# A change to a kernel

A Trainium2 kernel in Tile. Each change is traced through the code before it is run; then its result is given, and at the end why.

## The inputs

From the reference program:

~~~python
D_MODEL = 1024
BATCH = 1
SEQ = 256
DEPTH = 2
PLE_DIM = 256
D_FF = 2752
M_HEADS = 4
M_HEAD_DIM = 256
M_WIDTH = M_HEADS * M_HEAD_DIM
M_CHUNK = 64
CONV_K = 4
A_Q_HEADS = 16
A_KV_HEADS = 4
A_HEAD_DIM = 64
A_GROUP = A_Q_HEADS // A_KV_HEADS
A_WIDTH = A_Q_HEADS * A_HEAD_DIM
A_KV_WIDTH = A_KV_HEADS * A_HEAD_DIM
WINDOW = 128
A_BLOCK = 128
EPS = 1e-6
N_IN = 4 * M_WIDTH + 2 * M_HEADS + A_WIDTH + 2 * A_KV_WIDTH + 2 * D_MODEL
D_MIX = D_MODEL
A_DIM = D_MIX // 4
A_GROUPS = 4
A_CHUNK = 128
B_HEAD_DIM = 128
B_DIM = D_MIX // 2
B_HEADS = B_DIM // B_HEAD_DIM
B_CONV = 4
B_CHUNK = 64
C_HEAD_DIM = 64
C_DIM = D_MIX - A_DIM - B_DIM
C_HEADS = C_DIM // C_HEAD_DIM
C_CONFIGS = ((128, 1), (512, 4), (2048, 16))
C_QBLOCK = 128
ROPE_THETA = 10000.0
IN_SIZES = (A_DIM, A_DIM, 3 * B_DIM, B_DIM, B_HEADS, B_HEADS, C_DIM, C_DIM, C_DIM)
D_IN = sum(IN_SIZES)
D_FF_2 = ((8 * D_MODEL // 3 + 127) // 128) * 128
N_EXPERTS = 8
TOP_K = 2
N_DENSE = (DEPTH + 1) // 2
def setup_inputs(seed=0):
    out = dict(first_inputs(seed))
    for name, value in second_inputs(seed + 1).items():
        if name != "x":
            out[name + "_2"] = value
    return out
def setup_inputs(seed=0):
    import zlib
    import numpy as np
    out = dict(_drawn_inputs(seed))
    spreads = {}
    factors = {'ffn1_norm': 2.697,
     'm_conv_b': 8.0,
     'm_igate_b': 46.714,
     'm_out_norm': 3.387,
     'a_q_norm': 8.0,
     'a_k_norm': 6.312,
     'a_sinks': 31.293,
     'ple_norm': 4.234,
     'a_ln_g_2': 26.464,
     'a_ln_b_2': 25.271,
     'a_bs_2': 22.019,
     'b_norm_g_2': 7.558}
    for name, (base, spread) in spreads.items():
        noise = np.random.default_rng([zlib.crc32(name.encode()), seed]).standard_normal(out[name].shape)
        drawn = base * np.exp(spread * noise) if base else spread * noise
        out[name] = __import__('jax').numpy.asarray(drawn.astype(out[name].dtype))
    for name, factor in factors.items():
        out[name] = (out[name] * factor).astype(out[name].dtype)
    return out
~~~

## The kernel

This version passes the check below. Parts that the changes do not touch are left out, as marked.

~~~python
from contextlib import ExitStack
import ml_dtypes
import numpy as np
import concourse.bass as bass
import concourse.tile as tile
from concourse import mybir
F32 = mybir.dt.float32
F32R = mybir.dt.float32r
BF16 = mybir.dt.bfloat16
I32 = mybir.dt.int32
AF = mybir.ActivationFunctionType
ALU = mybir.AluOpType
AX = mybir.AxisListType
D = 1024
T = 256
KD = D // 128
DEPTH = 2
FF1 = 2752
FF2 = 2816
EPS = 1e-6
NPIECE = 39
NROW = 6
NRAW = 4
NSPLIT = 6
LAG = 2
MIX1 = "vtvtotot"
def n_tiles(n):
    out, c = [], 0
    while n - c >= 1024 or n - c in (512, 768):
        out.append((c, 512))
        c += 512
    r = n - c
    if r > 512:
        a = (r // 2 + 127) // 128 * 128
        out += [(c, a), (c + a, r - a)]
    elif r:
        out.append((c, r))
    return out
def k_tiles(k):
    return [(c, min(128, k - c)) for c in range(0, k, 128)]
def group(s):
    return 4 if s > 256 else 8
def lay_cols(w, tiles=None):
    k, n = w.shape
    parts = []
    for c, s in tiles or n_tiles(n):
        gr = group(s)
        for g in range(0, k // 128, gr):
            m = min(gr, k // 128 - g)
            b = w[g * 128:(g + m) * 128, c:c + s].reshape(m, 128, s)
            parts.append(b.transpose(1, 0, 2).reshape(-1))
    return np.concatenate(parts)
def lay_rows(w):
    k, n = w.shape
    parts = []
    kt = k_tiles(k)
    for i in range(0, len(kt), 2):
        pair = kt[i:i + 2]
        if len(pair) == 2 and pair[1][1] == 128:
            b = w[pair[0][0]:pair[0][0] + 256].reshape(2, 128, n).transpose(1, 0, 2)
            parts.append(b.reshape(-1))
        else:
            for c, s in pair:
                parts.append(w[c:c + s].reshape(-1))
    return np.concatenate(parts)
class FT:
    def __init__(self, K, name, wide=False):
        self.K, self.name, self.wide, self.p = K, name, wide, {}
    def piece(self, i, b, t):
        key = (i, b // 2) if self.wide else (i, b // 4, t)
        if key not in self.p:
            for j in range(2):
                self.p[(j,) + key[1:]] = self.K.piece([128, 2, T] if self.wide else [128, 4, 128], F32R, self.name)
        return self.p[key]
    def blocks(self, i, b, m, t, w=128):
        p = self.piece(i, b, t)
        if self.wide:
            return p[:w, b % 2:b % 2 + m, t * 128:(t + 1) * 128]
        return p[:w, b % 4:b % 4 + m]
    def per(self):
        return 2 if self.wide else 4
    def stat(self, b, t, w=128):
        return tuple(self.blocks(i, b, 1, t, w).rearrange("p k t -> p (k t)") for i in range(2))
    def mov(self, b):
        return tuple(self.piece(i, b, 0)[:, b % 2] for i in range(2))
class Kernel:
    def __init__(self, tc, A, ctx):
        self.tc, self.nc, self.A = tc, tc.nc, A
        nc = self.nc
        pool = lambda name, bufs=1, **k: ctx.enter_context(tc.tile_pool(name=name, bufs=bufs, **k))
        self.cst = pool("cst")
        self.wp = pool("wp")
        self.sm = pool("sm")
        self.act = pool("act")
        self.pm = pool("pm", space=bass.MemoryType.PSUM)
        self.h = self.cst.tile([128, 2, D], F32, name="h")
        self.clock, self.tasks, self.count, self.depth = 0.0, [], 0, 0
    def spawn(self, gen, delay=0.0):
        self.count += 1
        t = [self.clock + delay, self.count, gen, False]
        self.tasks.append(t)
        return t
    def advance(self, t):
        self.depth += 1
        try:
            t[0] = self.clock + next(t[2])
        except StopIteration:
            t[3] = True
            self.tasks.remove(t)
        self.depth -= 1
    def step(self):
        while True:
            ready = [t for t in self.tasks if t[0] <= self.clock]
            if not ready:
                return
            self.advance(min(ready, key=lambda t: t[1]))
    def join(self, *ts):
        while not all(t[3] for t in ts):
            self.step()
            rest = [t for t in ts if not t[3]]
            if rest:
                self.clock = max(self.clock, min(t[0] for t in self.tasks))
    def mm(self, out, lhsT, rhs, start=True, stop=True):
        n = 1
        for d in out.shape[1:]:
            n *= d
        self.clock += max(n, 256) / 2400.0 if lhsT.dtype == F32R else max(n, 128) / 600.0
        return self.nc.tensor.matmul(out, lhsT, rhs, start=start, stop=stop)
    def tr(self, out, src):
        self.clock += 0.11
        return self.nc.tensor.transpose(out, src, self.ident)
    def load_consts(self):
        nc = self.nc
        self.ident = self.const("c_ident", 128)
        self.mhalf = self.cst.tile([128, 32], F32, name="mhalf")
        nc.vector.memset(self.mhalf, -0.5)
        warm = self.small([128, 1], "warm")
        nc.scalar.activation(warm, self.mhalf[:, 0:1], AF.Tanh)
    def load_consts_1(self):
        nc = self.nc
        self.identb = self.cst.tile([128, 128], BF16, name="identb")
        nc.vector.tensor_copy(self.identb, self.ident)
        self.le = self.const("c_le", 128)
        self.gt = self.const("c_gt", 128)
        self.band = self.const("c_band", 256, BF16)
        self.neg = self.band[:, 128:]
        self.ones = self.cst.tile([128, 128], F32, name="ones")
        nc.vector.memset(self.ones, 1.0)
        self.kz = [self.cst.tile([128, 2, T], F32, name=f"kz{j}") for j in range(4)]
        for p in self.kz:
            for c in range(2):
                nc.gpsimd.memset(p[64 - 64 * c:128 - 64 * c, c], 0.0)
    def load_consts_2(self):
        self.cos = self.const("c_cos", 128).rearrange("p (t d) -> p t d", t=2)
        self.sin = self.const("c_sin", 128).rearrange("p (t d) -> p t d", t=2)
        self.dmask = self.const("c_dmask", 256, BF16)
        self.dnum = self.const("c_dnum", 256, BF16)
        self.lev = self.const("c_lev", 128, BF16)
        self.levT = self.const("c_levT", 7 * 128, BF16).rearrange("p (l s) -> p l s", s=128)
        self.iota = self.const("c_iota", 256)
        self.before = self.const("c_before", 64, BF16).rearrange("p (e j) -> p e j", j=8)
    def const(self, name, n, dt=F32):
        t = self.cst.tile([128, n], dt, name=name)
        self.nc.scalar.dma_start(t, self.A[name])
        return t
    def piece(self, shape, dt=F32, name="pc"):
        return self.act.tile(shape, dt, tag="pc", name=name, bufs=NPIECE)
    def row(self, shape):
        return self.act.tile(shape, F32, tag="row", name="row", bufs=NROW)
    def t1(self, shape, name="t1", dt=F32):
        return self.act.tile(shape, dt, tag="t1", name=name, bufs=6)
    def small(self, shape, tag, bufs=1, dt=F32):
        return self.sm.tile(shape, dt, tag=tag, name=tag, bufs=bufs)
    def ps(self):
        tag = "pw" if self.depth else "ps"
        return self.pm.tile([128, 512], F32, tag=tag, name=tag, bufs=4)
    def bcast_row(self, src, n, tag=None, eng=None):
        out = []
        for c in range(0, n, 512):
            m = min(512, n - c)
            t = self.row([128, m]) if tag is None else self.small([128, m], tag)
            (eng or self.nc.scalar).dma_start(t, bass.AP(tensor=src.tensor, offset=src.offset + c, ap=[[0, 128], [1, m]]))
            out.append(t)
        return out if tag is None else out[0]
    def chunk(self, src, off, p, m, s):
        nc = self.nc
        f = m * s
        raw = self.wp.tile([128, 2048], F32, tag="raw", name="raw", bufs=NRAW)
        nc.sync.dma_start(raw[:p, :f], bass.AP(tensor=src.tensor, offset=src.offset + off, ap=[[f, p], [1, f]]))
        out = []
        step = max(1, 1024 // s)
        for j in range(0, m, step):
            n = min(step, m - j)
            wh = self.wp.tile([128, 1024], F32R, tag="wh", name="wh", bufs=NSPLIT)
            wl = self.wp.tile([128, 1024], F32R, tag="wl", name="wl", bufs=NSPLIT)
            r = raw[:p, j * s:(j + n) * s]
            nc.scalar.activation(wh[:p, :n * s], r, AF.Copy)
            nc.vector.tensor_tensor(wl[:p, :n * s], r, wh[:p, :n * s].bitcast(F32), op=ALU.subtract)
            out += [(wh[:p, i * s:(i + 1) * s], wl[:p, i * s:(i + 1) * s]) for i in range(n)]
        return out
    def chunks_cols(self, src, off, k, tiles):
        for i, (c, s) in enumerate(tiles):
            gr = group(s)
            for g in range(0, k // 128, gr):
                m = min(gr, k // 128 - g)
                w = self.chunk(src, off, 128, m, s)
                off += 128 * m * s
                yield i, [(g + j,) + w[j] for j in range(m)]
    def chunks_rows(self, src, off, k, n):
        kt = k_tiles(k)
        for i in range(0, len(kt), 2):
            pair = kt[i:i + 2]
            if len(pair) == 2 and pair[1][1] == 128:
                w = self.chunk(src, off, 128, 2, n)
                off += 256 * n
                yield [(i + j, 128) + w[j] for j in range(2)]
            else:
                for j, (c, s) in enumerate(pair):
                    w = self.chunk(src, off, s, 1, n)
                    off += s * n
                    yield [(i + j, s) + w[0]]
    def mm3(self, ps, a, b, start, stop):
        self.mm(ps, a[0], b[0], start, False)
        self.mm(ps, a[0], b[1], False, False)
        self.mm(ps, a[1], b[0], False, stop)
    def rstd(self, out, var):
        n = 1
        for s in out.shape[1:]:
            n *= s
        e = self.mhalf[:, :n]
        if len(out.shape) == 3:
            e = e.rearrange("p (a b) -> p a b", b=out.shape[2])
        self.nc.gpsimd.tensor_tensor(out, var, e, op=ALU.pow)
    def split(self, dst, b0, m, t, ps, last=128):
        nc = self.nc
        b = b0
        while b < b0 + m:
            n = min(dst.per() - b % dst.per(), b0 + m - b)
            w = 128
            if last != 128 and b + n == b0 + m:
                if n > 1:
                    n -= 1
                else:
                    w = last
            hi, lo = dst.blocks(0, b, n, t, w), dst.blocks(1, b, n, t, w)
            p3 = ps[:w, (b - b0) * 128:(b - b0 + n) * 128].rearrange("p (k t) -> p k t", t=128)
            nc.scalar.activation(hi, p3, AF.Copy)
            nc.vector.tensor_tensor(lo, p3, hi.bitcast(F32), op=ALU.subtract)
            b += n
    def to_T(self, src, n, dst, b0, t, last=128):
        ps = self.ps()
        for j in range(n):
            w = last if j == n - 1 else 128
            self.tr(ps[:w, j * 128:(j + 1) * 128], src[:, j * 128:j * 128 + w])
        self.split(dst, b0, n, t, ps, last)
    def norm_prep(self, gain, wide=False, eng=None):
        nc = self.nc
        gb = self.bcast_row(gain, D, eng=eng)
        x = FT(self, "x", wide)
        def chain(t):
            ss = self.small([128, 2], "ss", 4)
            junk = self.piece([128, D], BF16, "junk")
            nc.scalar.activation(junk, self.h[:, t], AF.Square, accum_out=ss[:, 0:1])
            nc.vector.tensor_scalar(ss[:, 0:1], ss[:, 0:1], 1.0 / D, EPS, op0=ALU.mult, op1=ALU.add)
            self.rstd(ss[:, 1:2], ss[:, 0:1])
            xn = []
            for c in range(2):
                xn.append(self.piece([128, 512], F32, "xn"))
                nc.vector.scalar_tensor_tensor(xn[c], self.h[:, t, c * 512:(c + 1) * 512], ss[:, 1:2], gb[c], op0=ALU.mult, op1=ALU.mult)
            yield 1.5
            for c in range(2):
                self.to_T(xn[c], 4, x, 4 * c, t)
                yield 0.0
            yield 1.0
        return self.prep(x, chain)
    def raw_prep(self, wide=False):
        x = FT(self, "x", wide)
        def chain(t):
            yield 1.0
            for c in range(2):
                self.to_T(self.h[:, t, c * 512:(c + 1) * 512], 4, x, 4 * c, t)
                yield 0.0
            yield 1.0
        return self.prep(x, chain)
    def prep(self, x, chain):
        x.chain, x.task = chain, {}
        return x
    def go(self, x, t, delay=0.0):
        if x is not None:
            x.task[t] = self.spawn(x.chain(t), delay)
    def need(self, x, *ts):
        for t in ts:
            if t in getattr(x, "task", {}):
                self.join(x.task[t])
    def stream(self, chunks, n, use):
        pend = []
        for i, ch in enumerate(chunks):
            use(0, ch)
            self.step()
            pend.append(ch)
            while len(pend) > (LAG if i < LAG or i >= n - LAG else 1):
                use(1, pend.pop(0))
                self.step()
        for ch in pend:
            use(1, ch)
            self.step()
    def proj(self, x, src, off, k, tiles, evac):
        nk = k // 128
        ps = {}
        def use(t, c):
            i, ch = c
            s = tiles[i][1]
            self.need(x, t)
            if ch[0][0] == 0:
                ps[i, t] = self.ps()
            for kk, wh, wl in ch:
                self.mm3(ps[i, t][:, :s], x.stat(kk, t), (wh, wl), kk == 0, kk == nk - 1)
            if ch[-1][0] == nk - 1:
                evac(i, t, ps.pop((i, t))[:, :s])
        self.stream(self.chunks_cols(src, off, k, tiles), sum((nk + group(s) - 1) // group(s) for c, s in tiles), use)
    def proj_T(self, x, src, off, k, tiles, evac):
        self.need(x, 0, 1)
        for i, ch in self.chunks_cols(src, off, k, tiles):
            ps = self.ps()
            s = tiles[i][1]
            for c in range(0, s, 128):
                w = min(128, s - c)
                for kk, wh, wl in ch:
                    self.mm3(ps[:w, 2 * c:2 * c + T], (wh[:, c:c + w], wl[:, c:c + w]), x.mov(kk), kk == 0, kk == k // 128 - 1)
            evac(i, ps)
            self.step()
    def rows_proj(self, x, src, k, evac):
        nb = (k + 127) // 128
        ps = {}
        def use(t, ch):
            self.need(x, t)
            for kk, p, wh, wl in ch:
                if kk == 0:
                    ps[t] = [self.ps() for n in range(2)]
                if ("blk", kk, t) in getattr(x, "task", {}):
                    self.join(x.task["blk", kk, t])
                for n in range(2):
                    self.mm3(ps[t][n], x.stat(kk, t, p), (wh[:, n * 512:(n + 1) * 512], wl[:, n * 512:(n + 1) * 512]),
                             kk == 0, kk == nb - 1)
            if ch[-1][0] == nb - 1:
                evac(t, ps.pop(t))
        self.stream(self.chunks_rows(src, 0, k, D), (nb + 1) // 2 + (1 if k % 128 else 0), use)
    def ffn(self, x, gate, down, ff, evac_down):
        nc = self.nc
        tiles = n_tiles(ff)
# ... lines 351 to 353 left out
        def chain(g, n, b, t, last):
            yield 1.2
            self.to_T(g, n, hT, b, t, last=last)
            yield 1.0
# ... lines 358 to 374 left out
    def add_h(self, scale, nxt):
        def ev(t, ps):
            for n in range(2):
                hs = self.h[:, t, n * 512:(n + 1) * 512]
                self.nc.vector.scalar_tensor_tensor(hs, ps[n], scale, hs, op0=ALU.mult, op1=ALU.add)
            self.go(nxt, t, 1.0)
        return ev
    def conv_silu2(self, out, ps, w, b):
        nc = self.nc
        y = self.t1([128, T], "cy")
        if b is None:
            nc.scalar.activation(y, ps, AF.Copy, scale=w[:, 3:4])
        else:
            nc.scalar.activation(y, ps, AF.Identity, scale=w[:, 3:4], bias=b)
# ... lines 389 to 409 left out
    def row_scale(self, ss, shape, scale, eps, tag):
        r = self.small(shape, tag, 2)
        self.nc.vector.tensor_scalar(r, ss, scale, eps, op0=ALU.mult, op1=ALU.add)
        o = self.small(shape, tag + "o", 2)
        self.rstd(o, r)
        return o
    def swa(self, za, l, haT):
        nc, A, v = self.nc, self.A, self.nc.vector
# ... lines 418 to 422 left out
        def prep(t):
# ... lines 424 to 446 left out
            for j in range(4):
                for c in range(2):
                    p = slice(64 * c, 64 * c + 64)
                    nc.scalar.activation(kz[j][p, c, t * 128:(t + 1) * 128], ps[p, j * 128:(j + 1) * 128], AF.Copy, scale=gq[p, 1:2])
            for b in range(0, 8, 4):
                ps = self.ps()
# ... lines 453 to 456 left out
                for j in (0, 2):
# ... lines 458 to 460 left out
                    nc.scalar.activation(aqT[g][:, :, t * 128:(t + 1) * 128],
                                         ps[:, j * 128:(j + 2) * 128].rearrange("p (j t) -> p j t", t=128), AF.Copy, scale=gq[:, 0:1])
            yield 4.0
        pT = {}
        def unit(t, kv, u, last):
# ... lines 466 to 480 left out
            v.tensor_scalar(nm, mx, -1.0, None, op0=ALU.mult)
            v.tensor_tensor(es, sinks[:, h0:h0 + nh], mx, op=ALU.subtract)
            for j in range(nh):
                nc.scalar.activation(s[:, j], p3[:, j], AF.Exp, bias=nm[:, j:j + 1], scale=0.125, accum_out=den[:, j:j + 1])
# ... lines 485 to 503 left out
        def lane(i):
            for n, un in enumerate(units):
                if n % 2 == i:
                    yield from unit(*un)
# ... lines 508 to 512 left out
        def whole():
            ts = [self.spawn(prep(t)) for t in range(2)]
            while not all(t[3] for t in ts):
                yield 0.5
            ts = [self.spawn(lane(i), 1.5 * i) for i in range(2)]
            while not all(t[3] for t in ts):
                yield 0.5
        return whole()
    def trans_p(self, s, nh, t, pt, u):
        ps = self.ps()
        for b in range(t + 1):
            for j in range(nh):
                self.tr(ps[:, (b * nh + j) * 128:(b * nh + j + 1) * 128], s[:, j, b * 128:(b + 1) * 128])
        for b in range(t + 1):
            self.nc.scalar.activation(pt[b][:, u:u + nh], ps[:, b * nh * 128:(b + 1) * nh * 128].rearrange("p (j t) -> p j t", t=128), AF.Copy)
    def mlstm_decay(self, za, l, P, m):
        nc, A, v = self.nc, self.A, self.nc.vector
# ... lines 530 to 537 left out
        v.tensor_scalar(x, x, 0.0, None, op0=ALU.min)
        v.tensor_tensor(g[:, :, 4:8], x3, sp.rearrange("p (t h) -> p t h", h=4), op=ALU.subtract)
        G = [self.piece([128, 4, 128], F32, "G") for t in range(2)]
        for t in range(2):
# ... lines 542 to 552 left out
        for t in range(2):
            c = slice(4 * t, 4 * t + 4)
            p = [self.piece([128, 4, 128], F32, "mP") for _ in range(t + 1)]
            P.append(p)
            v.tensor_copy(m[:, 0, c], Fp[:, c])
            d = [self.ps() for _ in range(t + 1)]
# ... lines 559 to 572 left out
    def mlstm(self, qT, kT, vt, P, m, so, t, hmT):
# ... lines 574 to 586 left out
        for b in range(t + 1):
# ... lines 588 to 590 left out
            s = self.piece([128, 4, 128], F32, "sT")
            nc.scalar.activation(s, ps.rearrange("p (h k) -> p h k", k=128), AF.Copy)
            sT.append(s)
        if t:
            v.tensor_tensor(den, den, d2, op=ALU.add)
# ... lines 596 to 600 left out
        for h0 in range(0, 4, 2):
            num = self.ps()
            nums.append(num)
            for j in range(2):
                h = h0 + j
# ... lines 606 to 623 left out
    def hybrid_mix(self, l, x, nxt):
        nc, A = self.nc, self.A
        w = A["w_in"][l]
        off = 0
        P2 = lambda n: [[self.piece([128, 512], F32, n) for _ in range(2)] for _ in range(2)]
        tiles = [(0, 392), (392, 384), (776, 384), (1160, 384)]
# ... lines 630 to 632 left out
        def ev(i, t, ps):
            za[t][i] = self.piece([128, tiles[i][1]], F32, "za")
            nc.scalar.activation(za[t][i], ps, AF.Copy)
        self.proj(x, w, off, D, tiles, ev)
        off += D * 1544
# ... lines 638 to 647 left out
        def ev_qk(c, ps):
            qk[c // 2] = self.piece([128, 2, T], F32, "qk")
            for j in range(2):
                self.conv_silu2(qk[c // 2][:, j], ps[:, j * T:(j + 1) * T], cw[:, c + j], cw[:, c + j, 4:5])
        def ev_v(i, t, ps):
            vt[t][i] = self.piece([128, 512], F32, "vt")
            nc.scalar.activation(vt[t][i], ps, AF.Copy)
        def ev_o(i, t, ps):
            o = tho[t][i] = self.piece([128, 512], F32, "tho")
            nc.scalar.activation(o, ps, AF.Tanh, scale=0.5)
            nc.vector.scalar_tensor_tensor(o, o, 1.0, gn[i], op0=ALU.add, op1=ALU.mult)
# ... lines 659 to 671 left out
        def ev(i, t, ps):
            gates[t][i] = self.piece([128, 512], F32, "gate")
            nc.scalar.activation(gates[t][i], ps, AF.Tanh, scale=0.5)
        self.proj(x, w, off, D, t512 * 2, ev)
        self.join(swa)
        def ev(i, t, ps):
            o = gates[t][i]
            nc.vector.scalar_tensor_tensor(o, o, 1.0, ps, op0=ALU.add, op1=ALU.mult)
# ... lines 680 to 682 left out
        def chain(o, i, t):
            yield 1.5
            self.to_T(o, 4, mT, 4 * i, t)
            yield 1.0
        def ev(i, t, ps):
            o, u = gates[t][i], gates[t][2 + i]
            nc.vector.scalar_tensor_tensor(u, u, 1.0, ps, op0=ALU.add, op1=ALU.mult)
            nc.vector.tensor_tensor(o, o, u, op=ALU.add)
            task = self.spawn(chain(o, i, t))
            for j in range(4):
                mT.task["blk", 4 * i + j, t] = task
# ... lines 694 to 696 left out
    def ple(self, l, x, nxt):
        nc, A = self.nc, self.A
# ... lines 699 to 701 left out
        hi, lo = pT.piece(0, 0, 0), pT.piece(1, 0, 0)
        nc.scalar.activation(hi, pr, AF.Copy)
        nc.vector.tensor_tensor(lo, pr, hi.bitcast(F32), op=ALU.subtract)
        pp = [[None] * 2 for _ in range(2)]
        def ev(i, t, ps):
            pp[t][i] = self.piece([128, 512], F32, "pp")
            nc.scalar.activation(pp[t][i], ps, AF.Copy)
        self.proj(pT, A["ple_proj_w"][l], 0, 256, [(0, 512), (512, 512)], ev)
        def ev(t, ps):
            for n in range(2):
                h = self.h[:, t, n * 512:(n + 1) * 512]
                th = self.piece([128, 512], F32, "th")
                nc.scalar.activation(th, ps[n], AF.Tanh, scale=0.5)
                nc.vector.scalar_tensor_tensor(th, th, 1.0, pp[t][n], op0=ALU.add, op1=ALU.mult)
                nc.vector.scalar_tensor_tensor(h, th, 0.5, h, op0=ALU.mult, op1=ALU.add)
            self.go(nxt, t, 2.5)
# ... lines 718 to 746 left out
    def dilated(self, zc, yT, y0):
# ... lines 748 to 751 left out
        for t in range(2):
            parts = [(zc[t][0][:, 8:264], 0), (zc[t][0][:, 264:388], 256), (zc[t][1][:, :132], 380)]
            z = self.piece([128, 8, 64], F32, "rz")
            zf = z.rearrange("p h d -> p (h d)")
            zs.append(zf)
            for p, c in parts:
                nc.scalar.activation(zf[:, c:c + p.shape[-1]], p, AF.Copy)
            r = self.piece([128, 8, 64], F32, "rp")
            for c in range(2):
# ... lines 761 to 765 left out
        for t in range(2):
# ... lines 767 to 770 left out
            p3 = ps.rearrange("p (j t) -> p j t", t=128)
            nc.scalar.activation(qT[:, :, t * 128:(t + 1) * 128], p3[:, :2], AF.Copy)
            for j in range(2):
                for c in range(2):
                    p = slice(64 * c, 64 * c + 64)
                    nc.scalar.activation(kz[j][p, c, t * 128:(t + 1) * 128], p3[p, 2 + j], AF.Copy)
            yield 1.5
        def unit(t, u, pt):
# ... lines 779 to 800 left out
        def out(t, pt):
            o = self.ps()
            for j in range(2):
                for c in range(2):
                    h = 2 * j + c
                    for b in range(t + 1):
                        self.mm(o[64 * c:64 * c + 64, j * 128:(j + 1) * 128],
                                zc[b][1][:, 132 + 64 * h:132 + 64 * (h + 1)], pt[b][:, h], b == 0, b == t)
            self.split(yT, y0, 2, t, o)
        def one(t):
            pt = [self.piece([128, 4, 128], F32, "cpT") for _ in range(t + 1)]
            ts = [self.spawn(unit(t, u, pt), 1.0 * u) for u in range(0, 4, 4 // (t + 1))]
            while not all(x[3] for x in ts):
                yield 0.3
            out(t, pt)
            yield 1.0
        yield from one(0)
        yield from one(1)
    def delta_gates(self, zc, l, be, E):
        nc, A, v = self.nc, self.A, self.nc.vector
# ... lines 821 to 827 left out
        v.tensor_scalar(be, be, 0.5, 0.5, op0=ALU.mult, op1=ALU.add)
# ... lines 829 to 832 left out
        G = [self.piece([128, 4, 128], F32, "dG") for _ in range(2)]
# ... lines 834 to 852 left out
    def delta(self, kqv, be, E, gates, ys):
# ... lines 854 to 861 left out
        def scales(i, o):
            sqs = []
            for g in range(2):
                sqs.append(self.piece([128, 2, T], F32, "dsq"))
                nc.scalar.activation(sqs[-1], kqv[2 * i + g], AF.Square)
            yield 2.0
# ... lines 868 to 876 left out
        v.tensor_tensor(bk, be, kap, op=ALU.mult)
# ... lines 878 to 883 left out
        def m_part(t, b):
            e = E[t] if b == t else E[2]
            ps = self.ps()
            for h in range(4):
                mm(hs(ps, h), k(h, t), k(h, b))
            M = Ms[t, b] = pc("dM")
            for h in range(4):
                v.scalar_tensor_tensor(M[:, h], hs(ps, h), row[:, t, h:h + 1], e[:, h], op0=ALU.mult, op1=ALU.mult)
        def inverse(t):
            b4 = lambda a: a[:, None, :].to_broadcast([128, 4, 128])
            M = Ms[t, t]
# ... lines 895 to 898 left out
            v.tensor_tensor(r, blk(ps), b4(self.levT[:, 0]), op=ALU.mult)
            v.tensor_tensor(r, b4(self.ident), r, op=ALU.subtract)
            yield 1.6
            for l in range(1, 7):
# ... lines 903 to 910 left out
                for h in range(4):
                    mm(hs(ps, h), tT[:, h], y[:, h])
                v.tensor_tensor(r, r, blk(ps), op=ALU.subtract)
                yield 0.9
        def a_part():
# ... lines 916 to 943 left out
        for t, b in order:
            m_part(t, b)
            yield 0.0
            if b == t:
                ts.append(self.spawn(inverse(t), 2.0))
        ts.append(self.spawn(a_part(), 1.0))
        while not all(t[3] for t in ts):
            yield 0.3
        w = []
        for t in range(2):
            vb = As["v", t]
            if t:
                ps = self.ps()
                for h in range(4):
                    mm(hs(ps, h), As["m"][:, h], w[0][:, h])
                v.tensor_tensor(vb, vb, blk(ps), op=ALU.subtract)
                yield 1.0
            ps = self.ps()
            for h in range(4):
                mm(hs(ps, h), R[t][:, h], vb[:, h])
            wt = pc("dw")
            nc.scalar.activation(wt, blk(ps), AF.Copy)
            w.append(wt)
            yield 0.8
            def out(t):
# ... lines 969 to 985 left out
    def trans4(self, a, o):
        ps = self.ps()
        for h in range(4):
            self.tr(ps[:, h * 128:(h + 1) * 128], a[:, h])
        self.nc.scalar.activation(o, ps.rearrange("p (h s) -> p h s", s=128), AF.Copy)
        return o
    def add_ln(self, g, b, nxt, out=None):
        nc, v = self.nc, self.nc.vector
        alpha = (2.0 * DEPTH) ** 0.25
        gb, bb = self.bcast_row(g, D), self.bcast_row(b, D)
        def ev(t, ps, sums=None):
            h = self.h[:, t]
            st = self.small([128, 6], "lst", 2)
            if sums is None:
                sums = st[:, 0:2]
                for n in range(2):
                    c = slice(n * 512, (n + 1) * 512)
                    v.scalar_tensor_tensor(h[:, c], h[:, c], alpha, ps[n], op0=ALU.mult, op1=ALU.add, accum_out=sums[:, n:n + 1])
            v.tensor_tensor(st[:, 2:3], sums[:, 0:1], sums[:, 1:2], op=ALU.add)
            v.tensor_scalar(st[:, 2:3], st[:, 2:3], -1.0 / D, None, op0=ALU.mult)
            junk = self.piece([128, D], BF16, "junk")
            nc.scalar.activation(junk, h, AF.Square, bias=st[:, 2:3], accum_out=st[:, 3:4])
            v.tensor_scalar(st[:, 4:5], st[:, 3:4], 1.0 / D, 1e-5, op0=ALU.mult, op1=ALU.add)
            self.rstd(st[:, 5:6], st[:, 4:5])
            for n in range(2):
                c = slice(n * 512, (n + 1) * 512)
                v.scalar_tensor_tensor(h[:, c], h[:, c], st[:, 2:3], gb[n], op0=ALU.add, op1=ALU.mult)
            for n in range(2):
                c = slice(n * 512, (n + 1) * 512)
                v.scalar_tensor_tensor(h[:, c], h[:, c], st[:, 5:6], bb[n], op0=ALU.mult, op1=ALU.add)
                if out is not None:
                    nc.sync.dma_start(out[:, t, c], h[:, c])
            self.go(nxt, t, 1.0)
        return ev
    def mix2(self, l, x, nxt):
        nc, A, v = self.nc, self.A, self.nc.vector
        w = A["w_in_2"][l]
        off = 0
        cw = self.small([128, 12, 4], "cw2")
        nc.scalar.dma_start(cw, A["conv_2"][l])
        zc = [[None] * 2 for _ in range(2)]
        def ev(i, t, ps):
            zc[t][i] = self.piece([128, 388], F32, "zc")
            nc.scalar.activation(zc[t][i], ps, AF.Copy)
        self.proj(x, w, off, D, [(0, 388), (388, 388)], ev)
        off += D * 776
        be, E, yT = self.small([128, 2, 4], "dbe"), [None] * 3, FT(self, "yT")
        gates = self.spawn(self.delta_gates(zc, l, be, E), 0.5)
        dil = self.spawn(self.dilated(zc, yT, 0), 1.0)
        kqv = {}
        def ev_T(c, ps):
            kqv[c // 2] = self.piece([128, 2, T], F32, "kqv")
            for j in range(2):
                self.conv_silu2(kqv[c // 2][:, j], ps[:, j * T:(j + 1) * T], cw[:, c + j], None)
            if c % 4 == 2:
                kqv["kqv"[c // 4]] = True
        def part(i):
            self.proj_T(x, w, off, D, [(0, 256), (256, 256)], lambda c, ps: ev_T(4 * i + 2 * c, ps))
        ys = [None, None]
        part(0)
        off += D * 512
        delta = self.spawn(self.delta(kqv, be, E, gates, ys), 2.0)
        K = {"ln_g": self.bcast_row(A["a_ln_g_2"][l], 256, "alg"), "ln_b": self.bcast_row(A["a_ln_b_2"][l], 256, "alb")}
        K["ws"] = self.row([128, 4, 128])
        nc.scalar.dma_start(K["ws"], A["a_ws_2"][l])
        nc.gpsimd.tensor_tensor(K["ws"], K["ws"], self.le[:, None, :].to_broadcast([128, 4, 128]), op=ALU.mult)
        K["bs"] = self.small([128, 4], "abs")
        nc.scalar.dma_start(K["bs"], A["a_bs_2"][l])
        gm = []
        def ev(i, t, ps):
            gm.append(self.spawn(self.gmlp(ps, t, K, yT, 2)))
        self.proj(x, w, off, D, [(0, 512)], ev)
        off += D * 512
        part(1)
        off += D * 512
        ng = self.bcast_row(A["b_norm_g_2"][l], 128, "dng")
        v.tensor_scalar(ng, ng, 0.5, None, op0=ALU.mult)
        zs = [None, None]
        def ev(i, t, ps):
            z = zs[t] = self.piece([128, 512], F32, "zs")
            z3 = z.rearrange("p (h d) -> p h d", d=128)
            nc.scalar.activation(z, ps, AF.Tanh, scale=0.5)
            v.scalar_tensor_tensor(z, z, 1.0, ps, op0=ALU.add, op1=ALU.mult)
            v.tensor_tensor(z3, z3, ng[:, None, :].to_broadcast([128, 4, 128]), op=ALU.mult)
        self.proj(x, w, off, D, [(0, 512)], ev)
        off += D * 512
        part(2)
        yT.task = {}
        def fin(t):
            while ys[t] is None:
                yield 0.3
            z3 = zs[t].rearrange("p (h d) -> p h d", d=128)
            yield 3.0
            v.tensor_tensor(z3, z3, ys[t], op=ALU.mult)
            yield 0.8
            self.to_T(zs[t], 4, yT, 4, t)
            yield 1.0
        fs = [self.spawn(fin(t)) for t in range(2)]
        for t in range(2):
            for b in range(8):
                yT.task["blk", b, t] = [dil, dil, gm[t], gm[t]][b] if b < 4 else fs[t]
        self.rows_proj(yT, A["w_out_2"][l], D, self.add_ln(A["ln1_g_2"][l], A["ln1_b_2"][l], nxt))
    def moe(self, x):
        nc, A, v = self.nc, self.A, self.nc.vector
        rw = self.t1([128, KD, 8], "rw")
        nc.scalar.dma_start(rw, A["moe_router_2"])
        rh = [self.t1([128, KD, 8], n, F32R) for n in ("rh", "rl")]
        v.tensor_copy(rh[0], rw)
        v.tensor_tensor(rh[1], rw, rh[0].bitcast(F32), op=ALU.subtract)
        rt = self.small([128, 3, 2, 8], "rt")
        sel, pos, cmb = [rt[:, i] for i in range(3)]
        over = self.small([128, 1], "rover", dt=I32)
        xt = [[[None] * 2 for t in range(2)] for i in range(2)]
        def tokens(t):
            while not x.task[t][3]:
                yield 0.5
            for c in range(2):
                for i in range(2):
                    xt[i][t][c] = self.piece([128, 512], F32R, "xt")
                h = self.h[:, t, c * 512:(c + 1) * 512]
                nc.scalar.activation(xt[0][t][c], h, AF.Copy)
                v.tensor_tensor(xt[1][t][c], h, xt[0][t][c].bitcast(F32), op=ALU.subtract)
                nc.scalar.activation(h, h, AF.Copy, scale=(2.0 * DEPTH) ** 0.25)
        def router():
            while not (x.task[0][3] and x.task[1][3]):
                yield 0.5
            ps = self.ps()
            for k in range(KD):
                self.mm3(ps[:8, :T], (rh[0][:, k], rh[1][:, k]), x.mov(k), k == 0, k == KD - 1)
            lT = self.t1([8, T], "lT")
            nc.scalar.activation(lT, ps[:8, :T], AF.Copy)
            yield 0.5
            ps = self.ps()
            for t in range(2):
                nc.tensor.transpose(ps[:, 8 * t:8 * t + 8], lT[:, t * 128:(t + 1) * 128], self.ident[:8, :8])
            yield 0.5
            self.route(ps[:, :16].rearrange("p (t e) -> p t e", e=8), sel, cmb)
            yield 2.5
            ps = self.ps()
            mm = self.mm
            mm(ps[:, 0:8], self.le, sel[:, 0])
            mm(ps[:, 8:16], self.ones, sel[:, 0], True, False)
            mm(ps[:, 8:16], self.le, sel[:, 1], False, True)
            mm(ps[:, 16:24], self.ones, sel[:, 0], True, False)
            mm(ps[:, 16:24], self.ones, sel[:, 1], False, True)
            v.tensor_tensor(pos, ps[:, 0:16].rearrange("p (t e) -> p t e", e=8), sel, op=ALU.mult)
            v.tensor_scalar(pos, pos, -1.0, None, op0=ALU.add)
            top = self.small([128, 2], "rtop")
            v.tensor_reduce(top[:, 0:1], ps[:, 16:24], AX.X, ALU.max)
            v.tensor_scalar(top[:, 0:1], top[:, 0:1], -128.0, 0.0, op0=ALU.add, op1=ALU.max)
            v.tensor_copy(over, top[:, 0:1])
            yield 1.0
        routed = self.spawn(router())
        for t in range(2):
            self.spawn(tokens(t))
        g = [None] * 2
        def ev(i, t, ps):
            if i == 0:
                g[t] = self.piece([128, 512], F32, "ga")
                nc.scalar.activation(g[t], ps, AF.Silu)
            else:
                v.tensor_tensor(g[t], g[t], ps, op=ALU.mult)
        self.proj(x, A["moe_gu_2"], 0, D, n_tiles(FF2)[:1] * 2, ev)
        self.join(routed)
        sums = self.small([128, 2, 2], "sums")
        self.experts(xt, pos, cmb, 0, sums, g)
        n = nc.values_load(over[0:1, 0:1], min_val=0, max_val=128)
        with self.tc.If(n > 0):
            self.experts(xt, pos, cmb, 128, sums)
        return sums
    def route(self, ps, sel, cmb):
        nc, v = self.nc, self.nc.vector
        lg = self.small([128, 2, 8], "lg")
        c = self.small([128, 2, 2, 8, 8], "rc")
        st = self.small([128, 4], "rst")
        full = [128, 2, 8, 8]
        v.tensor_copy(lg, ps)
        this, other = lg[:, :, :, None].to_broadcast(full), lg[:, :, None, :].to_broadcast(full)
        v.tensor_reduce(st[:, 0:2], lg, AX.X, ALU.max)
        v.tensor_scalar(st[:, 0:2], st[:, 0:2], -1.0, None, op0=ALU.mult)
        v.tensor_tensor(c[:, 0], other, this, op=ALU.is_gt)
        v.tensor_tensor(c[:, 1], other, this, op=ALU.is_equal)
        for t in range(2):
            nc.scalar.activation(lg[:, t], lg[:, t], AF.Exp, bias=st[:, t:t + 1])
        v.tensor_tensor(c[:, 1], c[:, 1], self.before[:, None].to_broadcast(full), op=ALU.mult)
        v.tensor_tensor(c[:, 0], c[:, 0], c[:, 1], op=ALU.add)
        v.tensor_reduce(sel, c[:, 0], AX.X, ALU.add)
        v.tensor_scalar(sel, sel, 1.5, None, op0=ALU.is_lt)
        v.tensor_tensor(cmb, lg, sel, op=ALU.mult)
        v.tensor_reduce(st[:, 2:4], cmb, AX.X, ALU.add)
        v.reciprocal(st[:, 2:4], st[:, 2:4])
        v.tensor_tensor(cmb, cmb, st[:, 2:4, None].to_broadcast([128, 2, 8]), op=ALU.mult)
    def gather(self, xt, pos, cmb, e0, first, out, g=None):
        nc, v = self.nc, self.nc.vector
        s = self.piece([128, 2, 2, 128], F32, "S")
        sr = self.piece([128, 2, 2, 128], F32R, "Sr")
        for t in range(2):
            for j in range(2):
                v.tensor_scalar(s[:, t, j], self.iota[:, first:first + 128], pos[:, t, e0 + j:e0 + j + 1], None, op0=ALU.is_equal)
        nc.scalar.activation(sr, s, AF.Copy)
        yield 1.5
        if g:
# ... lines 1188 to 1192 left out
            p3 = ps.rearrange("p (b s) -> p b s", s=128)
            nc.scalar.activation(hh[0], p3, AF.Copy)
            v.tensor_tensor(hh[1], p3, hh[0].bitcast(F32), op=ALU.subtract)
            out.append(hh)
        xe = FT(self, "xe", wide=True)
        for k in range(0, KD, 2):
            for i in range(2):
                ps = self.ps()
                for kk in range(2):
                    f = (k + kk) * 128
                    for t in range(2):
                        self.mm(ps[:, kk * T:(kk + 1) * T], xt[i][t][f // 512][:, f % 512:f % 512 + 128],
                                sr[:, t].rearrange("p j s -> p (j s)"), t == 0, t == 1)
                nc.scalar.activation(xe.piece(i, k, 0), ps.rearrange("p (k s) -> p k s", k=2), AF.Copy)
            yield 0.0 if g else 3.0
        ps = self.ps()
# ... lines 1209 to 1211 left out
        sT = self.piece([128, 2, 2, 128], F32R, "ST")
        nc.scalar.activation(sT, ps.rearrange("p (j t s) -> p j t s", j=2, t=2), AF.Copy)
        ps = self.ps()
        cm = self.small([128, 2], "cm", 2)
# ... lines 1216 to 1221 left out
    def experts(self, xt, pos, cmb, first, sums, g=None):
        nc, A, v = self.nc, self.A, self.nc.vector
        tiles = n_tiles(FF2)
# ... lines 1225 to 1228 left out
        def back(e, down, sT, cm):
            j = e % 2
            yh = []
            for c in range(2):
                yh.append([self.piece([128, 512], F32R, "yh") for _ in range(2)])
                nc.scalar.activation(yh[c][0], down[c], AF.Copy, scale=cm[:, j:j + 1])
                v.scalar_tensor_tensor(yh[c][1], down[c], cm[:, j:j + 1], yh[c][0].bitcast(F32), op0=ALU.mult, op1=ALU.subtract)
            yield 2.0
            for t in range(2):
# ... lines 1238 to 1247 left out
        def turn(g, nb, hh):
            yield 1.2
            ps = self.ps()
            for b in range(nb):
                self.tr(ps[:, b * 128:(b + 1) * 128], g[:, b * 128:(b + 1) * 128])
            hh += [self.piece([128, 4, 128], F32R, "hh") for _ in range(2)]
            p3 = ps[:, :nb * 128].rearrange("p (b s) -> p b s", s=128)
            nc.scalar.activation(hh[0][:, :nb], p3, AF.Copy)
            v.tensor_tensor(hh[1][:, :nb], p3, hh[0][:, :nb].bitcast(F32), op=ALU.subtract)
            yield 1.0
        def up(x, n, j, gen):
            s = tiles[n][1]
            g = self.piece([128, 512], F32, "ga")
            for m in range(2):
                ps = self.ps()
                for _ in range(KD // group(s)):
                    i, ch = next(gen)
                    for kk, wh, wl in ch:
                        self.mm3(ps[:, :s], x.stat(kk, j), (wh, wl), kk == 0, kk == KD - 1)
                    self.step()
                if m == 0:
# ... lines 1269 to 1273 left out
        def dn(n, hT, task, down, gen):
            for _ in range(tiles[n][1] // 256):
                for kk, p, wh, wl in next(gen):
                    self.join(task)
                    if kk == 0:
                        down.extend(self.ps() for _ in range(2))
                    b = kk - tiles[n][0] // 128
                    for c in range(2):
                        self.mm3(down[c], (hT[0][:, b], hT[1][:, b]), (wh[:, c * 512:(c + 1) * 512], wl[:, c * 512:(c + 1) * 512]),
                                 kk == 0, kk == FF2 // 128 - 1)
                self.step()
        prev, last = None, None
        for e in range(8):
# ... lines 1287 to 1291 left out
            n0 = 1 if g and e == 0 else 0
            gen_gu = self.chunks_cols(A["moe_gu_2"], e * size_gu + n0 * 2 * D * tiles[0][1], D, [x for x in tiles[n0:] for _ in range(2)])
            gen_dn = self.chunks_rows(A["moe_dn_2"], e * size_dn, FF2, D)
            for n in range(nt):
# ... lines 1296 to 1307 left out
    def run(self, x, out):
        nc, A = self.nc, self.A
        rows = lambda a: a.rearrange("(t p) d -> p t d", p=128)
        nc.sync.dma_start(self.h[:, 0], rows(x)[:, 0])
        self.load_consts()
        y = self.norm_prep(A["ffn1_norm"][0], eng=nc.sync)
        self.go(y, 0)
        self.need(y, 0)
        def second(x):
            nc.sync.dma_start(self.h[:, 1], rows(x)[:, 1])
            self.load_consts_1()
            yield from y.chain(1)
# ... lines 1320 to 1347 left out
NEG = -1.0e30
def consts():
# ... lines 1350 to 1355 left out
    for l in range(7):
        b = 1 << l
        lev.append((i[:, None] // (2 * b) == i[None, :] // (2 * b)) & (i[:, None] // b % 2 == 1) & (i[None, :] // b % 2 == 0))
    lev = [m.astype(np.float32) for m in lev]
    off = 128 + i[:, None] - np.arange(256)[None, :]
# ... lines 1361 to 1366 left out
    return {
# ... lines 1368 to 1373 left out
        "c_iota": np.tile(np.arange(256, dtype=np.float32), (128, 1)),
        "c_before": half(np.tile((np.arange(8)[None, :] < np.arange(8)[:, None]).astype(np.float32).reshape(-1), (128, 1))),
# ... lines 1376 to 1418 left out
def lay_pairs(a, b, tiles):
    return np.concatenate([lay_cols(m, [t]) for t in tiles for m in (a, b)])
def lay_moe(I):
    return {
        "moe_router_2": I["moe_router_2"][0].reshape(KD, 128, 8).transpose(1, 0, 2).copy(),
        "moe_gu_2": np.concatenate([lay_pairs(a, b, n_tiles(FF2)) for a, b in zip(I["moe_w_gate_2"][0], I["moe_w_up_2"][0])]),
        "moe_dn_2": np.concatenate([lay_rows(w) for w in I["moe_w_down_2"][0]]),
    }
def layout(I):
    I = {k: np.asarray(v) for k, v in I.items()}
# ... lines 1429 to 1442 left out
def kernel(**inputs):
# ... lines 1444 to 1446 left out
    arrays, A = {}, {}
    for name, a in layout(inputs).items():
        name_d = f"in_{name}_dram"
        arrays[name_d] = np.ascontiguousarray(a)
        A[name] = nc.dram_tensor(name_d, a.shape, mybir.dt.from_np(a.dtype), kind="ExternalInput").ap()
    out = nc.dram_tensor("out_0_dram", (T, D), F32, kind="ExternalOutput").ap()
    with tile.TileContext(nc) as tc, ExitStack() as ctx:
        Kernel(tc, A, ctx).run(A["x"], out)
    r = run_bass_kernel_spmd(nc, [arrays], core_ids=[0])
    return r.results[0]["out_0_dram"].reshape(1, T, D)
~~~

## The check

Each version is built for the chip and then run in the instruction-level simulator with its race detector on. The run must end, and the outputs must be finite and agree with the reference within bounds. A version can fail by a data race, a semaphore race, a deadlock, NaN or inf, wrong values, a read of memory that it has not written, or a refusal by the build. The simulator fills memory that was never written with NaN and refuses most reads of bytes that still belong to an earlier tile. Tile gives a tile its slot at its first write; tiles of one tag take their slots in the order in which the code first writes them, while other ready work may be reordered; a deadlock over slots is found when the kernel is built.

## Change 1, to the kernel above

~~~diff
--- before.py
+++ after.py
@@ -23,6 +23,7 @@
 NRAW = 4
 NSPLIT = 6
 LAG = 2
+NEARLY = 2
 MIX1 = "vtvtotot"
 def n_tiles(n):
     out, c = [], 0
@@ -95,6 +96,7 @@
         self.pm = pool("pm", space=bass.MemoryType.PSUM)
         self.h = self.cst.tile([128, 2, D], F32, name="h")
         self.clock, self.tasks, self.count, self.depth = 0.0, [], 0, 0
+        self.early = {}
     def spawn(self, gen, delay=0.0):
         self.count += 1
         t = [self.clock + delay, self.count, gen, False]
@@ -185,9 +187,20 @@
     def chunk(self, src, off, p, m, s):
         nc = self.nc
         f = m * s
+        out = []
+        early = self.early.pop((src.tensor.name, src.offset + off), [])
+        for i, q in enumerate(early):
+            if i % 2 == 0:
+                wh = self.wp.tile([128, 1024], F32R, tag="wh", name="wh", bufs=NSPLIT)
+                wl = self.wp.tile([128, 1024], F32R, tag="wl", name="wl", bufs=NSPLIT)
+            w = wh[:, i % 2 * 512:i % 2 * 512 + 512], wl[:, i % 2 * 512:i % 2 * 512 + 512]
+            nc.scalar.activation(w[0], q, AF.Copy)
+            nc.vector.tensor_tensor(w[1], q, w[0].bitcast(F32), op=ALU.subtract)
+            out.append(w)
+        if out:
+            return out
         raw = self.wp.tile([128, 2048], F32, tag="raw", name="raw", bufs=NRAW)
         nc.sync.dma_start(raw[:p, :f], bass.AP(tensor=src.tensor, offset=src.offset + off, ap=[[f, p], [1, f]]))
-        out = []
         step = max(1, 1024 // s)
         for j in range(0, m, step):
             n = min(step, m - j)
@@ -198,6 +211,11 @@
             nc.vector.tensor_tensor(wl[:p, :n * s], r, wh[:p, :n * s].bitcast(F32), op=ALU.subtract)
             out += [(wh[:p, i * s:(i + 1) * s], wl[:p, i * s:(i + 1) * s]) for i in range(n)]
         return out
+    def ahead(self, src, off):
+        q = self.early[src.tensor.name, src.offset + off] = []
+        for j in range(4):
+            q.append(self.piece([128, 512], F32, "early"))
+            self.nc.sync.dma_start(q[j], bass.AP(tensor=src.tensor, offset=src.offset + off + j * 512, ap=[[2048, 128], [1, 512]]))
     def chunks_cols(self, src, off, k, tiles):
         for i, (c, s) in enumerate(tiles):
             gr = group(s)
@@ -1087,6 +1105,8 @@
         self.rows_proj(yT, A["w_out_2"][l], D, self.add_ln(A["ln1_g_2"][l], A["ln1_b_2"][l], nxt))
     def moe(self, x):
         nc, A, v = self.nc, self.A, self.nc.vector
+        for i in range(NEARLY):
+            self.ahead(A["moe_gu_2"], i * 512 * 512)
         rw = self.t1([128, KD, 8], "rw")
         nc.scalar.dma_start(rw, A["moe_router_2"])
         rh = [self.t1([128, KD, 8], n, F32R) for n in ("rh", "rl")]
~~~

### Trace

1. Hunks in order.
- `NEARLY = 2`: a new module constant.
- `self.early = {}` in `Kernel.__init__`: a host-side dictionary.
- `chunk`: `out = []` moves up. A popped list of "early" tiles is converted into tag `wh`/`wl` tiles (6 slots each) and returned before any `raw` tile is made.
- `ahead`: takes four `pc` tiles (39 slots) and fills them by DMAs on `nc.sync`.
- `moe`: calls `ahead` on `moe_gu_2` at offsets 0 and 262144, before the router load. No PSUM bank is touched, and no semaphore is written by hand.

2. Do the keys match?
- `ahead` stores under `(src.tensor.name, src.offset + off)` with off = 0 and 512·512 = 262144.
- The consumer is `self.proj(x, A["moe_gu_2"], 0, D, n_tiles(FF2)[:1] * 2, ev)`. For 2816, `n_tiles` starts with `(0, 512)`, so the list is two 512-wide tiles.
- In `chunks_cols`, `group(512)` is 4 and k//128 is 8, so each tile gives two chunks. `off += 128 * m * s` is 128·4·512 = 262144, so offsets run 0, 262144, 524288, 786432.
- The first two are exactly the stored keys, through the same AP. The last two find nothing, get `[]`, and load through `raw`.

3. Are the loaded numbers the ones `raw` would hold?
- The old AP is `[[f, p], [1, f]]` with f = 2048: partition p holds elements 2048p to 2048p+2047, and block j is columns 512j to 512j+511.
- `ahead` reads offset + 512j with `[[2048, 128], [1, 512]]`, which is the same block j on every partition.
- The farthest element is 127·2048 + 3·512 + 511 = 262143 inside the chunk, so the access stays in bounds. The values agree.

4. Conversion, by hand.
- i = 0: new `wh`, `wl`, columns 0..511. i = 1: the same tiles, columns 512..1023. i = 2: new tiles, columns 0..511. i = 3: columns 512..1023.
- `out` holds four pairs, and `yield i, [(g + j,) + w[j] for j in range(m)]` uses m = 4.
- The old route for s = 512 has `step = 1024 // 512 = 2`, which is also two `wh` and two `wl` tiles per chunk. Slot demand on these tags is unchanged.
- Each half of each tile is written by ScalarE, then VectorE subtracts; the full 512 columns of 128 partitions are covered before `mm3` reads `wh`.

5. Operand rules.
- ScalarE reads an F32 SBUF tile and writes F32R; VectorE reads two SBUF tensors, both from partition 0, and writes F32R. The Trainium skill warns of a Vector instruction whose two SBUF inputs start in different quadrants; here both start in quadrant 0.
- The DMA is F32 to F32 on the sync queue, so there is no cast, which the skill allows only from GpSimd.
- `w[0].bitcast(F32)` is a slice bitcast, like `wh[:p, :n * s].bitcast(F32)`.
- The `pc` tile is [128, 512] F32, 2 KiB per partition, the same size as `[128, 2, T]` F32, so the pool does not grow.

6. Could a second reader meet a consumed or stale entry?
- `experts(..., 0, sums, g)` sets `n0 = 1` for e = 0, so its gate/up offset starts at 2·1024·512 = 1048576, past both keys.
- Inside `tc.If(n > 0)` there is no `g`, so n0 = 0 and offset 0 is asked for again. `self.early.pop` already removed that key during `proj`, so that path loads through `raw` within the conditional block. No early tile is read there.

7. Can the eight extra `pc` tiles close a slot cycle?
- The early tiles are first written ahead of `xt`, `ga` and the not yet written part of `x`.
- To get slots they need earlier tiles released. Tiles of `mix2` are last read by its own tasks and by `rows_proj`, whose `"blk"` joins cover `dil`, `gm` and `fs`; those instructions stand earlier in the code. Their weights stand earlier on the sync queue too.
- What may be live across the call is the `next` prep: `raw_prep`-style `x` when wide has 4 pairs × 2 = 8 tiles. Which prep `run` passes is left out, but `x.mov(k)` in the router requires the wide form.

8. Does releasing the early tiles depend on something behind them?
- `stream` pulls `self.chunk` from the generator before `use(0, ch)` calls `need(x, 0)`. The conversions therefore stand in the code ahead of the joined `x` work.
- They need only the DMA and `wh`/`wl` slots. Chunk 0 takes slots 1–2 and chunk 1 takes 3–4 of six, counted after the `w_out_2` tiles, which are freed by matmuls already in the code.
- With `LAG` 2, chunk 0's `use(1)` comes only after chunk 2 has been converted: three chunks take 6 of 6 `wh`, the same peak as without the change.

9. Peak of `pc` in this window: early 8, `x` 8, `xt` 2·2·2 = 8, `ga` 2, total 26 of 39. The early tiles are fully read after the second conversion, before `self.experts` allocates `S`, `Sr` or `xe`. The bodies of `experts` and `gather` are partly left out, but no early tile lives into them.

10. Is there an unordered access? Each `early` tile has one DMA writer and two readers, all through Tile tiles, so the waits are generated. The DRAM side is only read. A later occupant of the slot waits for both readers through the release. Nothing relies on DMA queue order, which the Trainium skill says does not order completions.

11. Is `moe` entered twice, reloading keys? `lay_moe` takes index `[0]` of each weight, and with DEPTH = 2 there is one dense and one expert layer. The call site in `run` is left out; even a second entry would store and pop the same pairs again.

12. Weighing: no fault stands. The riskiest access is the claim of eight `pc` slots before `xt` and the not yet written part of `x` are written; the closing line is `for i, ch in enumerate(chunks): use(0, ch)`, where the generator issues the conversions before any join on `x`. The remaining doubt is an unseen long-lived `pc` tile in `run`. The forecast is a pass.

Verdict before the run: it passes the check (chance of passing: 88 in 100).

### Result

The version passed the check.

## Why change 1 passed

A near version deadlocked:

~~~text
DeadlockException: Deadlock detected!
Tile raw_17088 (needed by I-17089, InstDMACopy from kernel.py::200) is waiting for a slot of tag 'raw' (without tag= or offset=, a tile's tag is its name) of pool 'wp' (bufs=4); all of that tag's slots are held by raw_16780, raw_16874, raw_17042, raw_17064.
Tile wh_16740 (needed by I-16742, InstActivation from kernel.py::194) is waiting for a slot of tag 'wh' (without tag= or offset=, a tile's tag is its name) of pool 'wp' (bufs=6); all of that tag's slots are held by wh_16693, wh_16697, wh_16701, wh_16705, wh_16732, wh_16736.
If the tiles on a line above must be live at the same time, raise bufs= for their tag or give some of them another tag.
[cut]
~~~

From that version to this one:

~~~diff
--- before.py
+++ after.py
@@ -189,10 +189,13 @@
         f = m * s
         out = []
-        for q in self.early.pop((src.tensor.name, src.offset + off), []):
-            wh = self.wp.tile([128, 1024], F32R, tag="wh", name="wh", bufs=NSPLIT)[:, :512]
-            wl = self.wp.tile([128, 1024], F32R, tag="wl", name="wl", bufs=NSPLIT)[:, :512]
-            nc.scalar.activation(wh, q, AF.Copy)
-            nc.vector.tensor_tensor(wl, q, wh.bitcast(F32), op=ALU.subtract)
-            out += [(wh, wl)]
+        early = self.early.pop((src.tensor.name, src.offset + off), [])
+        for i, q in enumerate(early):
+            if i % 2 == 0:
+                wh = self.wp.tile([128, 1024], F32R, tag="wh", name="wh", bufs=NSPLIT)
+                wl = self.wp.tile([128, 1024], F32R, tag="wl", name="wl", bufs=NSPLIT)
+            w = wh[:, i % 2 * 512:i % 2 * 512 + 512], wl[:, i % 2 * 512:i % 2 * 512 + 512]
+            nc.scalar.activation(w[0], q, AF.Copy)
+            nc.vector.tensor_tensor(w[1], q, w[0].bitcast(F32), op=ALU.subtract)
+            out.append(w)
         if out:
             return out
~~~

The easiest place to break was the six `wh` slots (`NSPLIT = 6`). The early list holds four 512-column tiles per chunk, and `if i % 2 == 0:` takes a new `wh`/`wl` pair only for i = 0 and 2. The halves of one tile are chosen by `i % 2 * 512`, so a chunk costs two slots, as on the `raw` route.

For this `proj`, n is 4, so `LAG if i < LAG or i >= n - LAG` gives 2 on every trip. Three chunks are converted before `use(1, pend.pop(0))` consumes the first: 3 × 2 = 6 slots, exactly enough.

The near version made one tile per early entry, four per chunk. Two chunks want eight, and neither has been released by its `use(1)`. The message fits: `wh_16740` waits while six are held, likely four of the first chunk and two of the second. The matmuls that would free them, `use(1)` of chunk 0, write a `ps` tile that the code first writes after the one of `use(0)` of chunk 2, and chunk 2's `wh` tiles come in the code behind `wh_16740`. The `raw` wait likely follows, since the loads are freed by conversions that also need `wh`.

The deciding rule comes from code and message together: tiles of a tag that must be live at once may not exceed `bufs`.

On a chip. No chip run of this version is shown, and a pass in the simulator leaves that open.

The trace in hindsight. The forecast was right. Steps 4 and 8 decided it: two `wh` per chunk, three chunks, 6 of 6.

Step 8, "The conversions therefore stand in the code ahead of the joined `x` work", and step 12, "the generator issues the conversions before any join on `x`", are false for the second early chunk: `stream` pulls it after `use(0, ch)` on the first, which has already called `need(x, 0)`. One of two conversions precedes that call.

Step 12 ranked the `pc` claim riskiest; the near run shows `wh`, already counted in step 8, was the tight place. The pass settles the `pc` doubt of steps 7 and 9, which rested on left-out `run` and `experts`, and the second entry of step 11.

To carry over. When a prefetch route replaces a converting loader, count the pool slots each chunk takes and multiply by the chunks the consumer's lag keeps live before the first release, then compare with `bufs`.
